# A change to a kernel

A Trainium2 kernel in Tile. Each change is traced through the code before it is run; then its result is given, and at the end why.

## The inputs

From the reference program:

~~~python
D_MODEL = 1024
BATCH = 1
SEQ = 2048
DEPTH = 1
HEAD_DIM = 64
N_Q_HEADS = 8
N_KV_HEADS = 2
GQA_GROUP = N_Q_HEADS // N_KV_HEADS
D_ATTN = N_Q_HEADS * HEAD_DIM
D_KV = N_KV_HEADS * HEAD_DIM
N_CONV_GROUPS = 8
D_CONV = D_MODEL - D_ATTN
D_MIX = D_ATTN + D_CONV
D_IN = D_ATTN + 2 * D_KV + 3 * D_CONV
WINDOW = 128
BLOCK = 128
CONV_WIDTH = 3
D_FF = 2816
ROPE_THETA = 10000.0
EPS = 1e-6
N_MOD = 6
kernel_name = "hybrid_swa_shortconv_convffn_adaln"
_drawn_inputs = setup_inputs
def setup_inputs(seed: int = 0) -> dict:
    key = jax.random.key(seed)
    ks = jax.random.split(key, 20)
    f32 = jnp.float32
    nrm = lambda k, shape, scale: (jax.random.normal(k, shape, f32) * scale)
    gain = lambda k, shape: 1.0 + 0.05 * jax.random.normal(k, shape, f32)
    L = DEPTH
    return {
        "x": jax.random.normal(ks[0], (BATCH, SEQ, D_MODEL), f32),
        "c": jax.random.normal(ks[1], (BATCH, D_MODEL), f32),
        "positions": jnp.arange(SEQ, dtype=jnp.int32)[None, :]
                     + jax.random.randint(ks[2], (BATCH, 1), 0, 4096, dtype=jnp.int32),
        "ada_w": nrm(ks[3], (L, D_MODEL, N_MOD * D_MODEL), 0.5 * D_MODEL ** -0.5),
        "ada_b": nrm(ks[4], (L, N_MOD * D_MODEL), 0.02),
        "norm1_g": gain(ks[5], (L, D_MODEL)),
        "w_in": nrm(ks[6], (L, D_MODEL, D_IN), D_MODEL ** -0.5),
        "b_in": nrm(ks[7], (L, D_IN), 0.02),
        "conv_w": nrm(ks[8], (L, CONV_WIDTH, D_CONV), CONV_WIDTH ** -0.5),
        "attn_sinks": nrm(ks[9], (L, N_Q_HEADS), 0.5),
        "out_norm_attn_g": gain(ks[10], (L, D_ATTN)),
        "out_norm_conv_g": gain(ks[11], (L, D_CONV)),
        "w_o": nrm(ks[12], (L, D_MIX, D_MODEL), D_MIX ** -0.5),
        "norm2_g": gain(ks[13], (L, D_MODEL)),
        "w_up": nrm(ks[14], (L, D_MODEL, 2 * D_FF), D_MODEL ** -0.5),
        "ffn_conv_w": nrm(ks[15], (L, CONV_WIDTH, D_FF), CONV_WIDTH ** -0.5),
        "ffn_conv_b": nrm(ks[16], (L, D_FF), 0.02),
        "w_down": nrm(ks[17], (L, D_FF, D_MODEL), D_FF ** -0.5),
        "final_norm_g": gain(ks[18], (D_MODEL,)),
    }
def setup_inputs(seed=0):
    import zlib
    import numpy as np
    out = dict(_drawn_inputs(seed))
    spreads = {}
    factors = {'b_in': 4.135,
     'attn_sinks': 8.0,
     'out_norm_attn_g': 5.268,
     'out_norm_conv_g': 5.306,
     'norm2_g': 3.662,
     'ffn_conv_b': 8.0}
    for name, (base, spread) in spreads.items():
        noise = np.random.default_rng([zlib.crc32(name.encode()), seed]).standard_normal(out[name].shape)
        drawn = base * np.exp(spread * noise) if base else spread * noise
        out[name] = __import__('jax').numpy.asarray(drawn.astype(out[name].dtype))
    for name, factor in factors.items():
        out[name] = (out[name] * factor).astype(out[name].dtype)
    return out
~~~

## The kernel

This version passes the check below.

~~~python
import contextlib
import concourse.bass as bass
import concourse.tile as tile
from concourse import mybir
from concourse.masks import make_identity
F32 = mybir.dt.float32
F32R = mybir.dt.float32r
I32 = mybir.dt.int32
AF = mybir.ActivationFunctionType
ALU = mybir.AluOpType
PSUM = bass.MemoryType.PSUM
DRAM = bass.MemoryType.DRAM
D = 1024
S = 2048
FF = 2816
NFF = FF // 128
T = 512
NQ = S // T
NB = T // 128
EPS = 1e-6
MAGIC = 12582912.0
INV2PI = 0.15915494309189535
PI_F = 3.1415925
TWO_PI = (6.28125, 0.00193023681640625, 5.066394805908203e-06, 3.968374517882012e-09)
INV_FREQ = [
    '0x1.0000000000000p+0', '0x1.7ff2220000000p-1', '0x1.1feb340000000p-1', '0x1.afd1360000000p-2',
    '0x1.43d1360000000p-2', '0x1.e5a8480000000p-3', '0x1.6c310e0000000p-3', '0x1.111aee0000000p-3',
    '0x1.99999a0000000p-4', '0x1.33281c0000000p-4', '0x1.ccab860000000p-5', '0x1.59742a0000000p-5',
    '0x1.030dc40000000p-5', '0x1.8486a00000000p-6', '0x1.235a720000000p-6', '0x1.b4f7e20000000p-7',
    '0x1.47ae140000000p-7', '0x1.eb73600000000p-8', '0x1.7089380000000p-8', '0x1.145cee0000000p-8',
    '0x1.9e7c6e0000000p-9', '0x1.36d21a0000000p-9', '0x1.d22a500000000p-10', '0x1.5d931c0000000p-10',
    '0x1.0624de0000000p-10', '0x1.8929180000000p-11', '0x1.26d42c0000000p-11', '0x1.ba2e4c0000000p-12',
    '0x1.4b96be0000000p-12', '0x1.f150280000000p-13', '0x1.74eea60000000p-13', '0x1.17a8e40000000p-13',
]
PACK = [('b_in', 18), ('g1n', 8), ('g2n', 8), ('gf', 8), ('ga', 4), ('gc', 4), ('cw', 12),
        ('fw', 3 * NFF), ('fb', NFF), ('ada_b', 48), ('sink', 8), ('freq', 1)]
OFF = {}
_o = 0
for _n, _w in PACK:
    OFF[_n] = _o
    _o += _w
NP = _o
def body(tc, xT, pos, pk_d, c_d, ada_d, w_in, w_o, w_up, w_dn, outT):
    nc = tc.nc
    with tc.tile_pool(name="cst", bufs=1) as cst, \
         tc.tile_pool(name="sb", bufs=1) as sb, \
         tc.tile_pool(name="ps", bufs=1, space=PSUM) as pp, \
         tc.tile_pool(name="dr", bufs=1, space=DRAM) as dr:
        build(nc, tc, cst, sb, pp, dr, xT, pos, pk_d, c_d, ada_d, w_in, w_o, w_up, w_dn, outT)
def build(nc, tc, cst, sb, pp, dr, xT, pos, pk_d, c_d, ada_d, w_in, w_o, w_up, w_dn, outT):
    act = nc.scalar.activation
    vec = nc.vector
    pool = nc.gpsimd
    dma = nc.sync.dma_start
    static = [True]
    def mm(*a, **k):
        i = nc.tensor.matmul(*a, **k)
        if static[0]:
            tc.keep_in_program_order(i)
    def transpose(*a):
        i = nc.tensor.transpose(*a)
        if static[0]:
            tc.keep_in_program_order(i)
    PBUFS = {'ps': 2, 'sc': 2, 'tr': 2, 'pv': 1}
    def ps_tile(tag='ps'):
        return pp.tile([128, 512], F32, tag=tag, name=tag, bufs=PBUFS[tag])
    def aux_tile():
        return pp.tile([128, 512], F32, tag="aux", name="aux", bufs=1)
    TAGS = {'h': (1024, 8), 'y': (1024, 8), 'qs': (1024, 4), 'pp': (1024, 2), 'pt': (512, 6),
            'wr': (1024, 3), 'wh': (1024, 2), 'wl': (1024, 2), 'xa': (512, 3), 'sq': (512, 2), 'st': (512, 2),
            'rq': (512, 4), 'cv': (512, 2), 'cz': (514, 2), 'xr': (512, 2),
            'ya': (2048, 1), 'yc': (2048, 1), 'kt': (2560, 1), 'vt': (1280, 1)}
    def t(tag, shape=None, dt=F32):
        n, bufs = TAGS[tag]
        return sb.tile(shape or [128, n], dt, tag=tag, name=tag, bufs=bufs)
    pk = cst.tile([128, NP], F32, name="pk")
    nc.scalar.dma_start(pk, pk_d)
    def col(name, i, n=1):
        return pk[:, OFF[name] + i:OFF[name] + i + n]
    ident = cst.tile([128, 128], F32, name="ident")
    make_identity(nc, ident)
    ones = cst.tile([128, 128], F32, name="ones")
    vec.memset(ones, 1.0)
    sel = [t('pt', [128, 4, 128]) for _ in range(2)]
    for c in range(2):
        for i in range(4):
            s_ = sel[c][:, :, 32 * i:32 * i + 32]
            src = ident.rearrange("p (b f) -> p b f", b=4)
            if c == 1 and i % 2 == 0:
                pool.tensor_scalar(out=s_, in0=src, scalar1=-1.0, scalar2=None, op0=ALU.mult)
            else:
                pool.tensor_copy(s_, src)
    mask = cst.tile([128, 256], F32, name="mask")
    vec.memset(mask, 0.0)
    pool.affine_select(out=mask, in_=mask, pattern=[[1, 256]], compare_op=ALU.is_ge, fill=-1e30,
                       base=-1, channel_multiplier=-1)
    pool.affine_select(out=mask, in_=mask, pattern=[[-1, 256]], compare_op=ALU.is_ge, fill=-1e30,
                       base=128, channel_multiplier=1)
    negs = col('sink', 0, 8)
    vec.tensor_scalar(out=negs, in0=negs, scalar1=-1.0, scalar2=None, op0=ALU.mult)
    fwh = col('fw', 0, 4 * NFF)
    vec.tensor_scalar(out=fwh, in0=fwh, scalar1=0.5, scalar2=None, op0=ALU.mult)
    zh = cst.tile([128, 4, 2], F32, name="zh")
    vec.memset(zh, 0.0)
    gh = cst.tile([128, NFF, 2], F32, name="gh")
    vec.memset(gh, 0.0)
    s1 = cst.tile([128, 8], F32, name="s1")
    sh1 = cst.tile([128, 8], F32, name="sh1")
    g1 = cst.tile([128, 8], F32, name="g1")
    s2 = cst.tile([128, 8], F32, name="s2")
    sh2 = cst.tile([128, 8], F32, name="sh2")
    g2 = cst.tile([128, 8], F32, name="g2")
    x1d = dr.tile([8, 128, S], F32, name="x1d")
    rpd = dr.tile([3, 128, 512], F32, name="rpd")
    cr = cst.tile([128, 1024], F32, name="cr")
    def load_c():
        dma(cr, c_d.broadcast_to([128, 1024]))
        th = t('y')
        act(th, cr, AF.Tanh, scale=0.5)
        CRP = 0
        if CRP:
            pool.tensor_tensor(out=th, in0=th, in1=cr, op=ALU.mult)
            pool.tensor_tensor(out=cr, in0=th, in1=cr, op=ALU.add)
        else:
            vec.scalar_tensor_tensor(out=cr, in0=th, scalar=1.0, in1=cr, op0=ALU.add, op1=ALU.mult)
    def ada_dot(raw, o):
        return vec.tensor_tensor_reduce(out=raw, in0=raw, in1=cr, op0=ALU.mult, op1=ALU.add, scale=0.5, scalar=0.0, accum_out=o)
    ON_POOL = (4, 5, 6, 7)
    LAG = 2
    TAB = 2
    XRP = ()
    def ada_in(j, spare):
        if j in (1, 6):
            kt = t('kt')
            parts = [kt[:, 0:1024], kt[:, 1024:2048]]
        elif j == 4:
            parts = [spare, t('vt')[:, 0:1024]]
        else:
            parts = [t('pp' if j in (0, 5) else 'qs') for _ in range(2)]
        for i, r in enumerate(parts):
            lastd[0] = tc.keep_in_program_order(dma(r, ada_d[(8, 0)[i] + j]))
        return parts
    tail_ = [None]
    lastd = [None]
    def pin(f):
        with tc.issue_after(tail_[0].ins) if tail_[0] is not None else contextlib.nullcontext():
            i = f()
        tail_[0] = i[0] if isinstance(i, tuple) else i
        return tail_[0]
    def ada_a(j, raw):
        pin(lambda: ada_dot(raw[0], s1[:, j:j + 1]))
        if j in ON_POOL:
            pool.tensor_tensor(out=raw[1], in0=raw[1], in1=cr, op=ALU.mult)
            act(raw[1], raw[1], AF.Copy, scale=0.5, accum_out=sh1[:, j:j + 1])
        vec.tensor_tensor(out=s1[:, j:j + 1], in0=s1[:, j:j + 1], in1=col('ada_b', 8 + j), op=ALU.add)
        vec.scalar_tensor_tensor(out=s1[:, j:j + 1], in0=s1[:, j:j + 1], scalar=1.0, in1=col('g1n', j),
                                 op0=ALU.add, op1=ALU.mult)
    def ada_b(j, raw):
        if j not in ON_POOL:
            pin(lambda: ada_dot(raw[1], sh1[:, j:j + 1]))
        vec.tensor_tensor(out=sh1[:, j:j + 1], in0=sh1[:, j:j + 1], in1=col('ada_b', j), op=ALU.add)
    def reduce_angle(a, kk, r, tmp=None):
        eng = vec if tmp is None else pool
        def once(dst, src):
            eng.tensor_scalar(out=kk, in0=src, scalar1=INV2PI, scalar2=MAGIC, op0=ALU.mult, op1=ALU.add)
            eng.tensor_scalar(out=kk, in0=kk, scalar1=-MAGIC, scalar2=None, op0=ALU.add)
            for i, p in enumerate(TWO_PI):
                s = src if i == 0 else dst
                if tmp is None:
                    vec.scalar_tensor_tensor(out=dst, in0=kk, scalar=-p, in1=s, op0=ALU.mult, op1=ALU.add)
                else:
                    pool.tensor_scalar(out=tmp, in0=kk, scalar1=-p, scalar2=None, op0=ALU.mult)
                    pool.tensor_tensor(out=dst, in0=tmp, in1=s, op=ALU.add)
        eng.tensor_scalar(out=a, in0=a, scalar1=col('freq', 0), scalar2=None, op0=ALU.mult)
        once(r, a)
        once(a, r)
        eng.tensor_scalar(out=a, in0=a, scalar1=PI_F, scalar2=-PI_F, op0=ALU.min, op1=ALU.max)
    def cos_of(a, eng):
        eng.tensor_tensor(out=a, in0=a, in1=a, op=ALU.mult)
        eng.tensor_scalar(out=a, in0=a, scalar1=-2.0, scalar2=1.0, op0=ALU.mult, op1=ALU.add)
    def rope_first():
        w = t('sq')
        ang, kk, r, cs_ = (w[:, 128 * i:128 * i + 128] for i in range(4))
        pos0 = t('cz', [128, 514], I32)[:, 0:128]
        for b in range(4):
            dma(pos0[32 * b:32 * b + 32], pos[0:1, 128 * b:128 * b + 128].broadcast_to([32, 128]))
        vec.tensor_copy(ang, pos0)
        reduce_angle(ang, kk, r)
        act(cs_, ang, AF.Sin, scale=0.5)
        act(r, ang, AF.Sin)
        cos_of(cs_, vec)
        yield
        cs = cst.tile([128, 2, 512], F32, tag="cs", name="cs")
        for c, src in enumerate((cs_, r)):
            p = ps_tile('tr')
            for b in range(4):
                mm(p[:, 128 * b:128 * b + 128], sel[c][:, b], src, start=True, stop=True)
            act(cs[:, c], p, AF.Copy)
        yield cs
    def rope_tables():
        posi = t('pt', dt=I32)
        for g in range(4):
            dma(posi[32 * g:32 * g + 32], pos[g:g + 1].broadcast_to([32, 512]))
        ya, yb = t('y'), t('y')
        ang, kk, r1, r3 = ya[:, 0:512], ya[:, 512:1024], yb[:, 0:512], yb[:, 512:1024]
        pool.tensor_copy(ang, posi)
        reduce_angle(ang, kk, r1, r3)
        act(r1, ang, AF.Sin)
        act(r3, ang, AF.Sin, scale=0.5)
        cos_of(r3, pool)
        pool.tensor_scalar(out=kk, in0=r1, scalar1=-1.0, scalar2=None, op0=ALU.mult)
        for i, a in enumerate((r3, r1, kk)):
            dma(rpd[i], a)
    def ada_rest(i, c):
        dst, base = ((g1, 16), (sh2, 24), (s2, 32), (g2, 40))[i]
        for m in (2 * c, 2 * c + 1):
            raw = t('wr')
            dma(raw, ada_d[base + m])
            ada_dot(raw, dst[:, m:m + 1])
        o = dst[:, 2 * c:2 * c + 2]
        vec.tensor_tensor(out=o, in0=o, in1=col('ada_b', base + 2 * c, 2), op=ALU.add)
        if i == 2:
            vec.scalar_tensor_tensor(out=o, in0=o, scalar=1.0, in1=col('g2n', 2 * c, 2), op0=ALU.add, op1=ALU.mult)
    def rstd_cols(s, n, name='r4', bufs=2):
        m = s.shape[-1] // 128
        p = aux_tile()
        for c in range(m):
            mm(p[:, 2 * c:2 * c + 2], s[:, c * 128:(c + 1) * 128], ones[:, 0:2], start=True, stop=True)
        v = p[:, 0:2 * m:2]
        r = cst.tile([128, m], F32, tag=name, name=name, bufs=bufs)
        q = cst.tile([128, m], F32, tag='q4', name='q4', bufs=2)
        act(r, v, AF.Sqrt, scale=1.0 / n)
        vec.reciprocal(r, r)
        vec.tensor_tensor(out=q, in0=r, in1=r, op=ALU.mult)
        vec.scalar_tensor_tensor(out=q, in0=v, scalar=-0.5 / n, in1=q, op0=ALU.mult, op1=ALU.mult)
        vec.scalar_tensor_tensor(out=r, in0=q, scalar=1.5, in1=r, op0=ALU.add, op1=ALU.mult)
        return r
    diag = [None]
    def spread(r4, tag='st'):
        m = r4.shape[-1]
        g = t('sq')[:, 0:128 * m]
        diag[0] = vec.tensor_tensor(out=g.rearrange("p (m t) -> p m t", m=m), in0=ident.unsqueeze(1).to_broadcast([128, m, 128]),
                          in1=r4.unsqueeze(2).to_broadcast([128, m, 128]), op=ALU.mult)
        p = aux_tile()[:, 0:128 * m]
        mm(p, ones, g, start=True, stop=True)
        r = t(tag)[:, 0:128 * m]
        act(r, p, AF.Copy)
        return r
    class SumSq:
        def __init__(self, n):
            self.s = None
            self.n = n
            self.i = 0
        def add(self, src):
            if self.i == 0:
                self.s = t('st')
                self.r = None
                act(self.s, src, AF.Square)
            else:
                q = t('sq')
                act(q, src, AF.Square)
                vec.scalar_tensor_tensor(out=self.s, in0=q, scalar=EPS * self.n / 128 if self.i == 1 else 0.0,
                                         in1=self.s, op0=ALU.add, op1=ALU.add)
            self.i += 1
        def cols(self):
            self.r = rstd_cols(self.s, self.n)
        def rstd(self):
            if self.r is None:
                self.cols()
            return spread(self.r)
    def split(hi, lo, src, lo_eng):
        act(hi, src, AF.Copy)
        return lo_eng.tensor_tensor(out=lo, in0=src, in1=hi.bitcast(F32), op=ALU.subtract)
    def weights(src, tags=('wh', 'wl'), raw=None, hold=False):
        if raw is None:
            raw = t('wr')
        i = dma(raw, src)
        if hold:
            tc.keep_in_program_order(i)
        hi = t(tags[0], dt=F32R)
        lo = t(tags[1], dt=F32R)
        split(hi, lo, raw, pool)
        return hi, lo
    def mm3(p, w, k, a_hi, a_lo, first, last):
        wh = w[0][:, k * 128:(k + 1) * 128]
        wl = w[1][:, k * 128:(k + 1) * 128]
        mm(p, wh, a_hi, start=first, stop=False)
        mm(p, wh, a_lo, start=False, stop=False)
        mm(p, wl, a_hi, start=False, stop=last)
    lohi = (slice(0, 64), slice(64, 128))
    prev_k = [None]
    prev_v = [None]
    def norm1_stats(q):
        ss = SumSq(D)
        for k in range(8):
            xt = t('xa')
            i = dma(xt, xT[k][:, q * T:(q + 1) * T])
            if k == 0:
                tc.keep_in_program_order(i)
            ss.add(xt)
        return ss
    def norm1(q, r):
        h = []
        for k in range(8):
            xt = t('xa')
            dma(xt, xT[k][:, q * T:(q + 1) * T])
            vec.tensor_tensor(out=xt, in0=xt, in1=r, op=ALU.mult)
            act(xt, xt, AF.Identity, scale=s1[:, k:k + 1], bias=sh1[:, k:k + 1])
            hk = t('h', dt=F32R)
            split(hk[:, 0:T], hk[:, T:2 * T], xt, vec)
            h.append(hk)
        return h
    def start():
        ss = SumSq(D)
        xs = []
        CPOS = 3
        for k in range(8):
            xt = t(('rq', 'cv', 'cv', 'xr', 'xa', 'xr', 'xa', 'xa')[k])
            dma(xt, xT[k][:, 0:T])
            if k == CPOS:
                load_c()
            ss.add(xt)
            xs.append(xt)
        order = (4, 0, 1, 5, 2, 3)
        ps = {j: ps_tile(tg) for j, tg in zip(order, ('ps', 'ps', 'sc', 'sc', 'pv', 'tr'))}
        w = {}
        h = []
        done = {j: 0 for j in order}
        big = [t(tg) for tg in ('ya', 'yc')]
        spare = [b[:, 1024 * i:1024 * i + 1024] for b in big for i in range(2)]
        raws = {}
        SEQ = 'a0 w0 w1 w2 a1 w3 w4 a2 w5 a3 a4 a5 a6 a7'
        seq = SEQ.split()
        raw_w = [None, None, None] + spare[:3]
        def load(upto):
            while seq:
                s = seq.pop(0)
                i = int(s[1])
                if s[0] == 'a':
                    raws[i] = ada_in(i, spare[3])
                    if i == upto:
                        break
                else:
                    w[order[i]] = weights(w_in[order[i]], ('wh', 'wl') if i < 2 else ('y', 'y'), raw_w[i], True)
        load(1)
        los = []
        WARM = (0, 3, 4)
        def warm(n):
            if n:
                p = ps_tile('tr')
                for _ in range(n):
                    mm(p[:, 0:256], ones, mask, start=True, stop=True)
        warm(WARM[0])
        ss.cols()
        warm(WARM[1])
        r = ss.rstd()
        tail_[0] = diag[0]
        warm(WARM[2])
        ada_a(0, raws[0])
        ada_b(0, raws.pop(0))
        def feed(upto, tiles):
            for j in tiles:
                for kk in range(done[j], upto):
                    mm3(ps[j], w[j], kk, h[kk][:, 0:T], h[kk][:, T:2 * T], kk == 0, kk == 7)
                done[j] = upto
        AVAIL = 1, 1, 1, 2, 2, 3
        for k in range(8):
            if k + 2 < 8:
                load(k + 2)
            xt = xs[k]
            pin(lambda: vec.tensor_tensor(out=xt, in0=xt, in1=r, op=ALU.mult))
            act(xt, xt, AF.Identity, scale=s1[:, k:k + 1], bias=sh1[:, k:k + 1])
            hk = t('h', dt=F32R)
            ORD = 0
            if k + 1 < 8:
                ada_a(k + 1, raws[k + 1])
            if ORD and k + 1 < 8:
                ada_b(k + 1, raws.pop(k + 1))
            los.append(pin(lambda: split(hk[:, 0:T], hk[:, T:2 * T], xt, vec)))
            if not ORD and k + 1 < 8:
                ada_b(k + 1, raws.pop(k + 1))
            h.append(hk)
            feed(k, [j for i, j in enumerate(order) if AVAIL[i] <= k])
        GK = 3
        tab = rope_first()
        with tc.issue_after(los[GK].ins):
            next(tab)
        feed(8, order)
        return h, ps, next(tab)
    def steps(h, j, out):
        w = weights(w_in[j])
        p = ps_tile()
        for k in range(8):
            mm3(p, w, k, h[k][:, 0:T], h[k][:, T:2 * T], k == 0, k == 7)
            if k < 7:
                yield
        out(p)
        yield
    def evac_bias(p, j, tag):
        o = t(tag)
        act(o, p, AF.Identity, bias=col('b_in', j))
        return o
    def rope(raw, cs, mode=0):
        m = [pool if mode >> i & 1 else vec for i in range(3)]
        sw = t('sq')
        for i in range(4):
            dma(sw[32 * i:32 * i + 32], raw[32 * (i ^ 1):32 * (i ^ 1) + 32])
        m[0].tensor_tensor(out=raw, in0=raw, in1=cs[:, 0], op=ALU.mult)
        m[1].tensor_tensor(out=sw, in0=sw, in1=cs[:, 1], op=ALU.mult)
        m[2].tensor_tensor(out=raw, in0=raw, in1=sw, op=ALU.add)
        return raw
    def fdma(o, i):
        dma(o.bitcast(F32), i.bitcast(F32))
    RK = (2, 0, 0, 0)
    RQ = ((0, 0, 0, 0),) * 4
    SQ = ((0, 0, 1, 1),) + ((0, 0, 0, 0),) * 3
    class Attn:
        def __init__(self, q):
            self.q = q
            if q == 0:
                self.cs = cs0
            else:
                self.cs = cst.tile([128, 2, 512], F32, tag="cs", name="cs")
                for i in range(4):
                    for c, a in enumerate((0, 2 if i % 2 == 0 else 1)):
                        dma(self.cs[32 * i:32 * i + 32, c], rpd[a][32 * q:32 * q + 32])
            self.qs = [None] * 4
            self.P = {}
            self.pts = {}
            self.ya = None
        def k_out(self, p):
            kr = rope(evac_bias(p, 4, 'rq'), self.cs, RK[self.q])
            kt = self.kt = t('kt', [128, 2, 2, 640], F32R)
            for kv in range(2):
                own, oth = lohi[kv], lohi[1 - kv]
                split(kt[own, kv, 0, 128:640], kt[own, kv, 1, 128:640], kr[own], vec)
                act(kt[oth, kv, 0, 128:640], kr[own], AF.Copy)
                vec.tensor_tensor(out=kt[oth, kv, 1, 128:640], in0=kr[own], in1=kt[own, kv, 0, 128:640].bitcast(F32),
                                  op=ALU.subtract)
            if self.q > 0:
                fdma(kt[:, :, :, 0:128], prev_k[0])
            if self.q < NQ - 1:
                prev_k[0] = cst.tile([128, 2, 2, 128], F32R, tag="hk", name="hk")
                fdma(prev_k[0], kt[:, :, :, 512:640])
        def q_out(self, j):
            def f(p):
                qr = rope(evac_bias(p, j, 'rq'), self.cs, RQ[self.q][j])
                qt = self.qs[j] = t('qs', [128, 2, 512], F32R)
                for hh in range(2):
                    own, oth = lohi[hh], lohi[1 - hh]
                    split(qt[own, hh], qt[oth, hh], qr[own], pool if SQ[self.q][j] else vec)
            return f
        def v_out(self, p):
            self.vr = evac_bias(p, 5, 'rq')
        def v_fin(self):
            vt = self.vt = t('vt', [128, 5, 2, 2, 64], F32R)
            p = ps_tile('tr')
            for b in range(NB):
                transpose(p[:, b * 128:(b + 1) * 128], self.vr[:, b * 128:(b + 1) * 128], ident)
            pv = p.rearrange("p (b k d) -> p b k d", b=4, k=2)
            act(vt[:, 1:5, :, 0], pv, AF.Copy)
            vec.tensor_tensor(out=vt[:, 1:5, :, 1], in0=pv, in1=vt[:, 1:5, :, 0].bitcast(F32), op=ALU.subtract)
            if self.q > 0:
                fdma(vt[:, 0], prev_v[0])
            if self.q < NQ - 1:
                prev_v[0] = cst.tile([128, 2, 2, 64], F32R, tag="hv", name="hv")
                fdma(prev_v[0], vt[:, 4])
        def geo(self, g):
            kv, b = divmod(g, NB)
            first = self.q == 0 and b == 0
            return kv, b, 128 if first else 256, 128 if first else 128 * b
        def scores(self, g):
            kv, b, nk, k0 = self.geo(g)
            msk = mask[:, 256 - nk:]
            P = self.P[g] = t('pp', [128, 4, 256])
            mx, nm, den, es = (cst.tile([128, 4], F32, tag=n, name=n, bufs=2) for n in ('mx', 'nm', 'den', 'es'))
            for half in range(2):
                p = ps_tile('sc')
                for hh in range(2):
                    hd = kv * 4 + half * 2 + hh
                    lhs = self.qs[hd // 2][:, hd % 2, b * 128:(b + 1) * 128]
                    o = p[:, hh * 256:hh * 256 + nk]
                    for c in range(2):
                        mm(o, lhs, self.kt[:, kv, c, k0:k0 + nk], start=(c == 0), stop=(c == 1))
                for hh in range(2):
                    i = half * 2 + hh
                    vec.tensor_tensor_reduce(out=P[:, i, 0:nk], in0=p[:, hh * 256:hh * 256 + nk], in1=msk,
                                             op0=ALU.add, op1=ALU.max,
                                             scale=1.0, scalar=-3.0e38, accum_out=mx[:, i:i + 1])
            vec.scalar_tensor_tensor(out=nm, in0=mx, scalar=-0.125, in1=negs[:, kv * 4:kv * 4 + 4],
                                     op0=ALU.mult, op1=ALU.min)
            vec.tensor_tensor(out=es, in0=nm, in1=negs[:, kv * 4:kv * 4 + 4], op=ALU.subtract)
            for i in range(4):
                act(P[:, i, 0:nk], P[:, i, 0:nk], AF.Exp, bias=nm[:, i:i + 1], scale=0.125,
                    accum_out=den[:, i:i + 1])
            act(es, es, AF.Exp)
            vec.tensor_tensor(out=den, in0=den, in1=es, op=ALU.add)
            vec.reciprocal(den, den)
            for i in range(4):
                vec.tensor_scalar(out=P[:, i, 0:nk], in0=P[:, i, 0:nk], scalar1=den[:, i:i + 1], scalar2=None,
                                  op0=ALU.mult)
        def trans(self, g):
            kv, b, nk, k0 = self.geo(g)
            P = self.P.pop(g)
            self.pts[g] = []
            for kb in range(nk // 128):
                p = ps_tile('tr')
                for i in range(4):
                    transpose(p[:, i * 128:(i + 1) * 128], P[:, i, kb * 128:(kb + 1) * 128], ident)
                hi = t('pt', dt=F32R)
                lo = t('pt', dt=F32R)
                split(hi, lo, p, vec)
                self.pts[g].append((hi, lo))
        def pv(self, g):
            kv, b, nk, k0 = self.geo(g)
            pts = self.pts.pop(g)
            p = ps_tile('pv')
            for kb, pt in enumerate(pts):
                vs = self.vt[:, k0 // 128 + kb, kv].rearrange("p a d -> p (a d)")
                for i in range(2):
                    mm(p, vs, pt[i], start=(kb == 0 and i == 0), stop=(kb == len(pts) - 1 and i == 1))
            if self.ya is None:
                self.ya = t('ya', [128, 4, 512])
            sh = t('pt')
            own, oth = lohi[kv], lohi[1 - kv]
            act(sh[own], p[oth], AF.Copy)
            vec.tensor_tensor(out=self.ya[own, :, b * 128:(b + 1) * 128],
                              in0=p[own].rearrange("p (j t) -> p j t", j=4),
                              in1=sh[own].rearrange("p (j t) -> p j t", j=4), op=ALU.add)
    def conv_steps(q, h, yc, ss):
        for j in range(4):
            with tc.issue_after(tail_[0].ins) if q == 0 and j == 0 else contextlib.nullcontext(), \
                 tc.issue_after(lastd[0].ins) if q == 0 and j == 0 else contextlib.nullcontext():
                ada_rest(q, j)
            res = {}
            z = t('cz')
            vec.tensor_copy(z[:, 0:2], zh[:, j])
            def xs_out(p):
                res['xs'] = evac_bias(p, 14 + j, 'cv')
            def gb_out(p):
                vec.scalar_tensor_tensor(out=z[:, 2:], in0=p, scalar=col('b_in', 6 + j), in1=res['xs'],
                                         op0=ALU.add, op1=ALU.mult)
                vec.tensor_copy(zh[:, j], z[:, 512:514])
                cv = res['cv'] = t('cv')
                vec.tensor_scalar(out=cv, in0=z[:, 0:512], scalar1=col('cw', j), scalar2=None, op0=ALU.mult)
                for i in (1, 2):
                    vec.scalar_tensor_tensor(out=cv, in0=z[:, i:i + 512], scalar=col('cw', 4 * i + j), in1=cv,
                                             op0=ALU.mult, op1=ALU.add)
            def gc_out(p):
                vec.scalar_tensor_tensor(out=yc[:, j], in0=p, scalar=col('b_in', 10 + j), in1=res['cv'],
                                         op0=ALU.add, op1=ALU.mult)
            yield from steps(h, 14 + j, xs_out)
            if j == 3:
                for i in range(3):
                    ss.add(yc[:, i])
            yield from steps(h, 6 + j, gb_out)
            yield from steps(h, 10 + j, gc_out)
        ss.add(yc[:, 3])
    def group_split(y, gname, r):
        out = []
        for j in range(4):
            vec.scalar_tensor_tensor(out=y[:, j], in0=y[:, j], scalar=col(gname, j), in1=r,
                                     op0=ALU.mult, op1=ALU.mult)
            o = t('y', dt=F32R)
            split(o[:, 0:T], o[:, T:2 * T], y[:, j], vec)
            out.append(o)
        return out
    def out_half(ps, part, dp, ys, hook=None):
        w = weights(w_o[dp, part])
        for dd in range(2):
            if dd == 1 and hook is not None:
                hook()
            for k in range(4):
                mm3(ps[2 * dp + dd], w, 4 * dd + k, ys[k][:, 0:T], ys[k][:, T:2 * T],
                    part == 0 and k == 0, part == 1 and k == 3)
    def out_res(q, p, d, ss):
        tok = slice(q * T, (q + 1) * T)
        xr = t('xr')
        dma(xr, xT[d][:, tok])
        vec.scalar_tensor_tensor(out=xr, in0=p, scalar=g1[:, d:d + 1], in1=xr, op0=ALU.mult, op1=ALU.add)
        dma(x1d[d][:, tok], xr)
        ss.add(xr)
    r2 = [None] * NQ
    def norm2_store(q, ss):
        r2[q] = rstd_cols(ss.s, D, f'n2{q}', 1)
    def run(gen):
        for _ in gen:
            pass
    def chain(*gens):
        for g in gens:
            yield from g
    def norm2_steps(hf, h2):
        rb = []
        for b in range(2):
            rb.append(spread(r2[2 * hf + b]))
        xtags = ('xa', 'xa', 'xa', 'pt', 'pt') if hf == 0 else ('xr', 'xr', 'sq', 'sq')
        for k in range(8):
            if k < 7:
                tg = 'h' if k < 4 else 'qs' if k < 6 else 'pp'
                hi = t(tg, dt=F32R)
                lo = t(tg, dt=F32R)
                hb = [(hi[:, b * T:(b + 1) * T], lo[:, b * T:(b + 1) * T]) for b in range(2)]
            else:
                hb = [(t('pt', dt=F32R), t('pt', dt=F32R)) for b in range(2)]
            h2.append(hb)
            for b in range(2):
                xt = t(xtags[(2 * k + b) % len(xtags)])
                c0 = (2 * hf + b) * T
                dma(xt, x1d[k][:, c0:c0 + T])
                vec.tensor_tensor(out=xt, in0=xt, in1=rb[b], op=ALU.mult)
                act(xt, xt, AF.Identity, scale=s2[:, k:k + 1], bias=sh2[:, k:k + 1])
                split(hb[b][0], hb[b][1], xt, vec if hf == 0 and k % 2 else pool)
                yield
    h, ps0, cs0 = start()
    ss2 = None
    for q in range(NQ):
        A = Attn(q)
        yc = t('yc', [128, 4, 512])
        ssc = SumSq(D // 2)
        conv = conv_steps(q, h, yc, ssc)
        if q == 0:
            A.k_out(ps0[4])
            A.q_out(0)(ps0[0])
            A.q_out(1)(ps0[1])
            A.v_out(ps0[5])
            A.q_out(2)(ps0[2])
            A.q_out(3)(ps0[3])
            fill = conv
            LP0 = (24, 10), (2, 2, 1), (8, 6)
            lead, per, post = LP0
        else:
            run(steps(h, 4, A.k_out))
            run(steps(h, 0, A.q_out(0)))
            norm2_store(q - 1, ss2)
            run(steps(h, 1, A.q_out(1)))
            run(steps(h, 5, A.v_out))
            fill = chain(steps(h, 2, A.q_out(2)), steps(h, 3, A.q_out(3)), conv)
            LP1 = (10, 14), (3, 3, 2), (10, 6)
            lead, per, post = LP1
        def adv(n):
            for _ in range(n):
                next(fill, None)
        adv(lead[0])
        A.scores(0)
        adv(6)
        A.v_fin()
        adv(lead[1] - 6)
        n = 2 * NB
        for g in range(n + 1):
            if g < n - 1:
                A.scores(g + 1)
            adv(per[0])
            if q == 0 and g == TAB:
                rope_tables()
            if g == 5 and q < NQ - 1:
                ss1 = norm1_stats(q + 1)
            if g == 8 and q < NQ - 1:
                ss1.cols()
            if g > 0:
                A.pv(g - 1)
                adv(per[1])
            if g < n:
                A.trans(g)
                adv(per[2])
        ssa = SumSq(D // 2)
        for j in range(4):
            ssa.add(A.ya[:, j])
        adv(post[0])
        ssa.cols()
        adv(post[1])
        ya8 = group_split(A.ya, 'ga', ssa.rstd())
        run(fill)
        ps = [ps_tile(tg) for tg in ('ps', 'ps', 'sc', 'sc', 'tr', 'tr')]
        out_half(ps, 0, 0, ya8)
        ssc.cols()
        yc8 = []
        out_half(ps, 0, 1, ya8, hook=lambda: yc8.extend(group_split(yc, 'gc', ssc.rstd())))
        if q < NQ - 1:
            r1 = ss1.rstd()
        out_half(ps, 0, 2, ya8)
        if q < NQ - 1:
            h = norm1(q + 1, r1)
        else:
            h2 = []
            run(norm2_steps(0, h2))
        ss2 = SumSq(D)
        for dp in range(4):
            if dp == 3:
                ps += [ps_tile(tg) for tg in ('pv', 'ps')]
                out_half(ps, 0, 3, ya8)
            out_half(ps, 1, dp, yc8)
            for d in (2 * dp, 2 * dp + 1):
                out_res(q, ps[d], d, ss2)
    static[0] = True
    def up_steps(j, h2, blocks, res, f=None, mixed=False):
        w = weights(w_up[j])
        fh, fl = f or (t('y', dt=F32R), t('y', dt=F32R))
        res.append((fh, fl))
        pgs = [ps_tile('sc') for b in blocks]
        us = []
        def gate_out(b, p):
            G = t('cz')
            vec.tensor_copy(G[:, 0:2], gh[:, j])
            act(G[:, 2:], p, AF.Copy)
            vec.tensor_copy(gh[:, j], G[:, 512:514])
            u = t('xa')
            act(u, p, AF.Identity, scale=fwh[:, 2 * NFF + j:2 * NFF + j + 1],
                bias=fwh[:, 3 * NFF + j:3 * NFF + j + 1])
            for i in (0, 1):
                vec.scalar_tensor_tensor(out=u, in0=G[:, i:i + 512],
                                         scalar=fwh[:, i * NFF + j:i * NFF + j + 1], in1=u,
                                         op0=ALU.mult, op1=ALU.add)
            th = t('cv')
            act(th, u, AF.Tanh)
            vec.scalar_tensor_tensor(out=u, in0=th, scalar=1.0, in1=u, op0=ALU.add, op1=ALU.mult)
            us.append(u)
        def val_out(b, p, u):
            sl = slice(b * T, (b + 1) * T)
            vec.tensor_tensor(out=u, in0=u, in1=p, op=ALU.mult)
            split(fh[:, sl], fl[:, sl], u, vec)
        if mixed:
            wv = weights(w_up[NFF + j])
            pvs = [ps_tile('tr') for b in blocks]
            for k in range(8):
                for ww, pp_ in ((w, pgs), (wv, pvs)):
                    for b, p in zip(blocks, pp_):
                        mm3(p, ww, k, h2[k][b][0], h2[k][b][1], k == 0, k == 7)
                        yield
            for b, p in zip(blocks, pgs):
                gate_out(b, p)
            for b, p, u in zip(blocks, pvs, us):
                val_out(b, p, u)
            return
        for b, p in zip(blocks, pgs):
            for k in range(8):
                mm3(p, w, k, h2[k][b][0], h2[k][b][1], k == 0, k == 7)
                if k == 7:
                    gate_out(b, p)
                yield
        w = weights(w_up[NFF + j])
        for i, b in enumerate(blocks):
            p = ps_tile('tr')
            for k in range(8):
                mm3(p, w, k, h2[k][b][0], h2[k][b][1], k == 0, k == 7)
                if k == 7:
                    val_out(b, p, us[i])
                yield
    def down_weights(j):
        return weights(w_dn[j], ('y', 'y'))
    nd = [0]
    def down_ps(n=T):
        nd[0] += 1
        return ps_tile(('ps', 'ps', 'pv')[nd[0] % 3])[:, 0:n]
    def down_mm(p, fw, d, b, c0, n, first, last):
        sl = slice(b * T + c0, b * T + c0 + n)
        for i, ((fh, fl), w) in enumerate(fw):
            wh, wl = (a[:, d * 128:(d + 1) * 128] for a in w)
            mm(p, wh, fh[:, sl], start=(first and i == 0), stop=False)
            mm(p, wh, fl[:, sl], start=False, stop=False)
            mm(p, wl, fh[:, sl], start=False, stop=(last and i == len(fw) - 1))
    def down_acc(p, d, acc, b, c0, n):
        a = acc[b][d][:, c0:c0 + n]
        vec.scalar_tensor_tensor(out=a, in0=p, scalar=g2[:, d:d + 1], in1=a, op0=ALU.mult, op1=ALU.add)
        return a
    def downs(fw, acc, blocks=(0, 1)):
        for b in blocks:
            for d in range(8):
                p = down_ps()
                down_mm(p, fw, d, b, 0, T, True, True)
                down_acc(p, d, acc, b, 0, T)
                yield
    def weave(a, na, b, nb, lead):
        done = 0
        for i in range(na):
            next(a, None)
            want = max(0, i + 1 - lead) * nb // (na - lead)
            while done < want:
                next(b, None)
                done += 1
        run(a)
        run(b)
    def store(a, d, r, col0, n, on_pool=False, q=None):
        if on_pool:
            act(a, a, AF.Copy, scale=col('gf', d))
            pool.tensor_tensor(out=a, in0=a, in1=r, op=ALU.mult)
        else:
            vec.scalar_tensor_tensor(out=a, in0=a, scalar=col('gf', d), in1=r, op0=ALU.mult, op1=ALU.mult)
        (q or dma)(outT[d][:, col0:col0 + n], a)
    def final_steps(hf, b, acc, on_pool=False):
        ss = SumSq(D)
        for d in range(8):
            ss.add(acc[b][d])
        yield
        r = rstd_cols(ss.s, D)
        yield
        r = spread(r)
        yield
        for d in range(8):
            store(acc[b][d], d, r, (2 * hf + b) * T, T, on_pool)
            yield
    def acc_tiles():
        yb = [t(tg, [128, 4, 512]) for tg in ('ya', 'yc', 'kt')]
        rq = [t('rq') for _ in range(4)]
        return [[yb[d // 4][:, d % 4] for d in range(8)], [yb[2][:, d] if d < 4 else rq[d - 4] for d in range(8)]]
    def load_acc(hf, b, acc):
        for d in range(8):
            c0 = (2 * hf + b) * T
            dma(acc[b][d], x1d[d][:, c0:c0 + T])
    last = NFF - 2
    acc = acc_tiles()
    for b in range(2):
        load_acc(0, b, acc)
    res = []
    run(up_steps(0, h2, (0, 1), res))
    norm2_store(NQ - 1, ss2)
    wd = down_weights(0)
    for j in range(1, NFF - 1):
        d = downs([(res[-1], wd)], acc)
        weave(up_steps(j, h2, (0, 1), res), 32, d, 16, 4)
        wd = down_weights(j)
    d = downs([(res[-1], wd)], acc)
    h2n = []
    n2 = norm2_steps(1, h2n)
    u = up_steps(NFF - 1, h2, (0, 1), res, mixed=True)
    for i in range(32):
        next(u, None)
        if i % 2 == 1:
            next(n2, None)
        if i >= 2 and i % 2 == 0:
            next(d, None)
    run(u)
    run(d)
    run(n2)
    h2 = h2n
    wd = down_weights(NFF - 1)
    d = downs([(res[-1], wd)], acc)
    weave(up_steps(0, h2, (0, 1), res), 32, d, 16, 12)
    wd = down_weights(0)
    u = up_steps(1, h2, (0, 1), res)
    fin = [final_steps(0, b, acc) for b in range(2)]
    for i in range(32):
        if i in (1, 10, 16):
            next(fin[0])
        if i == 17:
            run(fin[0])
            load_acc(1, 0, acc)
        if i == 18:
            next(fin[1])
        next(u, None)
    run(u)
    d = downs([(res[-2], wd)], acc)
    wd = down_weights(1)
    d = chain(d, downs([(res[-1], wd)], acc))
    u = up_steps(2, h2, (0, 1), res)
    for i in range(32):
        if i in (9, 14):
            next(fin[1])
        if i == 15:
            run(fin[1])
            load_acc(1, 1, acc)
        next(u, None)
        for _ in range(1 if 7 <= i < 15 else 2 if i >= 21 else 0):
            next(d, None)
    run(u)
    run(d)
    wd = down_weights(2)
    d = downs([(res[-1], wd)], acc)
    for j in range(3, last):
        weave(up_steps(j, h2, (0, 1), res), 32, d, 16, 4)
        wd = down_weights(j)
        d = downs([(res[-1], wd)], acc)
    weave(chain(up_steps(last, h2, (0,), res), up_steps(last + 1, h2, (0,), res)), 32, d, 16, 4)
    fs = res[-2:]
    fw = [(fs[0], down_weights(last)), (fs[1], down_weights(last + 1))]
    weave(up_steps(last, h2, (1,), res, fs[0]), 16, downs(fw, acc, (0,)), 8, 8)
    fin = final_steps(1, 0, acc, True)
    u = up_steps(last + 1, h2, (1,), res, fs[1])
    for i in range(16):
        if i in (1, 11, 15):
            next(fin, None)
        next(u, None)
    run(u)
    run(fin)
    n = T // 2
    NPE = (3, 3)
    POOL0 = (6, 7)
    POOL1 = (2, 5)
    def piece(i, lead, hooks):
        c0 = i * n
        sq = t('st')[:, 0:n]
        tot = (aux_tile() if i == 0 else ps_tile('pv'))[:, 0:n]
        parts = []
        todo = []
        pl = [ps_tile(tg)[:, 0:n] for tg in ('ps', 'ps', 'sc', 'sc', 'tr', 'pv')[:lead]]
        for d in range(lead):
            down_mm(pl[d], fw[:1], d, 1, c0, n, True, False)
        for d in range(8):
            if d in hooks:
                hooks[d]()
            if d < lead:
                p = pl[d]
                down_mm(p, fw[1:], d, 1, c0, n, False, True)
            else:
                p = ps_tile(('ps', 'ps', 'sc', 'tr')[d % 4])[:, 0:n]
                down_mm(p, fw, d, 1, c0, n, True, True)
            a = down_acc(p, d, acc, 1, c0, n)
            parts.append(a)
            if d == 0:
                act(sq, a, AF.Square)
                continue
            q = t('sq')[:, 0:n]
            act(q, a, AF.Square)
            if d < 8 - NPE[i]:
                vec.scalar_tensor_tensor(out=sq, in0=q, scalar=EPS * D / 128 if d == 1 else 0.0, in1=sq,
                                         op0=ALU.add, op1=ALU.add)
                if d == 7 - NPE[i]:
                    todo.append(sq)
            else:
                todo.append(q)
                if len(todo) > 2:
                    mm(tot, ones, todo[len(todo) - 3], start=(len(todo) == 3), stop=False)
        return tot, todo, parts
    def close(tot, todo):
        m = max(0, len(todo) - 2)
        for i in range(m, len(todo)):
            mm(tot, ones, todo[i], start=(i == 0), stop=(i == len(todo) - 1))
    def rstd_wide(v):
        r = t('cv')[:, 0:n]
        q = t('cv')[:, 0:n]
        act(r, v, AF.Sqrt, scale=1.0 / D)
        vec.reciprocal(r, r)
        vec.tensor_tensor(out=q, in0=r, in1=r, op=ALU.mult)
        vec.scalar_tensor_tensor(out=q, in0=v, scalar=-0.5 / D, in1=q, op0=ALU.mult, op1=ALU.mult)
        vec.scalar_tensor_tensor(out=r, in0=q, scalar=1.5, in1=r, op0=ALU.add, op1=ALU.mult)
        return r
    tot, todo, parts = piece(0, 6, {})
    HK = 2
    tot1, todo1, parts1 = piece(1, 0, {HK: lambda: close(tot, todo)})
    close(tot1, todo1)
    r = rstd_wide(tot)
    for d in range(8):
        store(parts[d], d, r, 3 * T, n, d in POOL0)
    r = rstd_wide(tot1)
    for d in range(8):
        store(parts1[d], d, r, 3 * T + n, n, d in POOL1, nc.scalar.dma_start if d % 2 else None)
def pack_inputs(i):
    import numpy as np
    f = np.float32
    g = {k: np.asarray(v) for k, v in i.items()}
    def cols(v):
        return np.ascontiguousarray(v.reshape(-1, 128).T)
    head = np.arange(64)
    perm = np.concatenate([np.concatenate([j * 64 + head, (4 + j) * 64 + head]) for j in range(4)])
    pk = np.concatenate([
        cols(g['b_in'][0]), cols(g['norm1_g'][0]), cols(g['norm2_g'][0]), cols(g['final_norm_g']),
        cols(g['out_norm_attn_g'][0][perm]), cols(g['out_norm_conv_g'][0]),
        cols(g['conv_w'][0]), cols(g['ffn_conv_w'][0]), cols(g['ffn_conv_b'][0]), cols(g['ada_b'][0]),
        np.broadcast_to(g['attn_sinks'][0][None], (128, 8)),
        np.tile(np.array([float.fromhex(v) for v in INV_FREQ], f), 4)[:, None],
    ], axis=1)
    assert pk.shape == (128, NP)
    def stat(w):
        K, N = w.shape
        return np.ascontiguousarray(w.reshape(K // 128, 128, N // 128, 128).transpose(2, 1, 0, 3)).reshape(
            N // 128, 128, K)
    w_o = g['w_o'][0]
    w_o = np.concatenate([w_o[:512][perm], w_o[512:]], axis=0)
    w_o = w_o.reshape(2, 4, 128, 4, 2, 128).transpose(3, 0, 2, 4, 1, 5).reshape(4, 2, 128, 1024)
    a = dict(
        xT=g['x'][0].T.reshape(8, 128, S),
        pos=g['positions'].reshape(4, 512),
        pk=pk, c=g['c'], ada=g['ada_w'][0].T.reshape(48, 128, 1024),
        w_in=stat(g['w_in'][0]), w_o=w_o, w_up=stat(g['w_up'][0]),
        w_dn=g['w_down'][0].reshape(NFF, 128, D),
    )
    return {k: np.ascontiguousarray(v) for k, v in a.items()}
def kernel(**inputs):
    import numpy as np
    import concourse.bacc as bacc
    from concourse.bass_utils import run_bass_kernel_spmd
    arrays = pack_inputs(inputs)
    nc = bacc.Bacc("TRN2", target_bir_lowering=False, num_devices=1)
    args = [nc.dram_tensor(n, a.shape, mybir.dt.from_np(a.dtype), kind="ExternalInput").ap()
            for n, a in arrays.items()]
    outT = nc.dram_tensor("outT", (8, 128, S), F32, kind="ExternalOutput").ap()
    with tile.TileContext(nc, schedule_with_timeline_sim=True) as tc:
        body(tc, *args, outT)
    r = run_bass_kernel_spmd(nc, [arrays], core_ids=[0])
    y = r.results[0]["outT"].reshape(D, S)
    return np.ascontiguousarray(y.T).reshape(1, S, D)
~~~

## The check

Each version is built for the chip and then run in the instruction-level simulator with its race detector on. The run must end, and the outputs must be finite and agree with the reference within bounds. A version can fail by a data race, a semaphore race, a deadlock, NaN or inf, wrong values, a read of memory that it has not written, or a refusal by the build. The simulator fills memory that was never written with NaN and refuses most reads of bytes that still belong to an earlier tile. Tile gives a tile its slot at its first write; tiles of one tag take their slots in the order in which the code first writes them, while other ready work may be reordered; a deadlock over slots is found when the kernel is built. The race detector takes semaphore waits and drains, with what follows from them, as order. Queue order serves between TensorE's matmuls and transposes, except in the row-tile case below; on another engine it does not order a compute instruction's write after an earlier compute instruction's read, whatever the distance. It also counts as data races, when nothing orders them, two engines on one PSUM bank and 32-partition quadrant, reads included; two matmuls from different row tiles of one tiling mode into one bank and quadrant; and two Pool instructions in which different Q7 cores both read or both write the same 16 partitions, the cores being counted from each operand's start partition. A wait on an engine's compute instruction covers its earlier compute instructions. Most reads of SBUF or PSUM bytes last written under another tensor's name are refused, padding included.

## Change 1, to the kernel above

~~~diff
--- before.py
+++ after.py
@@ -226,7 +226,9 @@
         p = aux_tile()
         for c in range(m):
             mm(p[:, 2 * c:2 * c + 2], s[:, c * 128:(c + 1) * 128], ones[:, 0:2], start=True, stop=True)
-        v = p[:, 0:2 * m:2]
+        return rstd_of(p[:, 0:2 * m:2], n, name, bufs)
+    def rstd_of(v, n, name='r4', bufs=2):
+        m = v.shape[-1]
         r = cst.tile([128, m], F32, tag=name, name=name, bufs=bufs)
         q = cst.tile([128, m], F32, tag='q4', name='q4', bufs=2)
         act(r, v, AF.Sqrt, scale=1.0 / n)
@@ -692,6 +694,7 @@
             for d in (2 * dp, 2 * dp + 1):
                 out_res(q, ps[d], d, ss2)
     static[0] = True
+    tanh_ = [None]
     def up_steps(j, h2, blocks, res, f=None, mixed=False):
         w = weights(w_up[j])
         fh, fl = f or (t('y', dt=F32R), t('y', dt=F32R))
@@ -711,7 +714,7 @@
                                          scalar=fwh[:, i * NFF + j:i * NFF + j + 1], in1=u,
                                          op0=ALU.mult, op1=ALU.add)
             th = t('cv')
-            act(th, u, AF.Tanh)
+            tanh_[0] = act(th, u, AF.Tanh)
             vec.scalar_tensor_tensor(out=u, in0=th, scalar=1.0, in1=u, op0=ALU.add, op1=ALU.mult)
             us.append(u)
         def val_out(b, p, u):
@@ -880,6 +883,8 @@
             next(fin, None)
         next(u, None)
     run(u)
+    with tc.issue_after(tanh_[0].ins):
+        act(cst.tile([128, 1], F32, name="pre"), ones[:, 0:1], AF.Sqrt)
     run(fin)
     n = T // 2
     NPE = (3, 3)
@@ -888,7 +893,7 @@
     def piece(i, lead, hooks):
         c0 = i * n
         sq = t('st')[:, 0:n]
-        tot = (aux_tile() if i == 0 else ps_tile('pv'))[:, 0:n]
+        tot = aux_tile() if i == 0 else ps_tile('pv')
         parts = []
         todo = []
         pl = [ps_tile(tg)[:, 0:n] for tg in ('ps', 'ps', 'sc', 'sc', 'tr', 'pv')[:lead]]
@@ -908,7 +913,7 @@
             if d == 0:
                 act(sq, a, AF.Square)
                 continue
-            q = t('sq')[:, 0:n]
+            q = t('sq' if d < 8 - NPE[i] else 'pt')[:, 0:n]
             act(q, a, AF.Square)
             if d < 8 - NPE[i]:
                 vec.scalar_tensor_tensor(out=sq, in0=q, scalar=EPS * D / 128 if d == 1 else 0.0, in1=sq,
@@ -917,30 +922,26 @@
                     todo.append(sq)
             else:
                 todo.append(q)
-                if len(todo) > 2:
-                    mm(tot, ones, todo[len(todo) - 3], start=(len(todo) == 3), stop=False)
         return tot, todo, parts
     def close(tot, todo):
-        m = max(0, len(todo) - 2)
-        for i in range(m, len(todo)):
-            mm(tot, ones, todo[i], start=(i == 0), stop=(i == len(todo) - 1))
-    def rstd_wide(v):
-        r = t('cv')[:, 0:n]
-        q = t('cv')[:, 0:n]
-        act(r, v, AF.Sqrt, scale=1.0 / D)
-        vec.reciprocal(r, r)
-        vec.tensor_tensor(out=q, in0=r, in1=r, op=ALU.mult)
-        vec.scalar_tensor_tensor(out=q, in0=v, scalar=-0.5 / D, in1=q, op0=ALU.mult, op1=ALU.mult)
-        vec.scalar_tensor_tensor(out=r, in0=q, scalar=1.5, in1=r, op0=ALU.add, op1=ALU.mult)
-        return r
+        for c in range(n // 128):
+            for i, x in enumerate(todo):
+                mm(tot[:, 2 * c:2 * c + 2], x[:, c * 128:(c + 1) * 128], ones[:, 0:2],
+                   start=(i == 0), stop=(i == len(todo) - 1))
+        return rstd_of(tot[:, 0:n // 64:2], D)
     tot, todo, parts = piece(0, 6, {})
-    HK = 2
-    tot1, todo1, parts1 = piece(1, 0, {HK: lambda: close(tot, todo)})
-    close(tot1, todo1)
-    r = rstd_wide(tot)
+    HK = 5
+    r4 = []
+    tot1, todo1, parts1 = piece(1, 0, {HK: lambda: r4.append(close(tot, todo))})
+    R0 = 0
+    if R0:
+        r = spread(r4[0], 'cv')
+    s4 = close(tot1, todo1)
+    if not R0:
+        r = spread(r4[0], 'cv')
     for d in range(8):
         store(parts[d], d, r, 3 * T, n, d in POOL0)
-    r = rstd_wide(tot1)
+    r = spread(s4, 'cv')
     for d in range(8):
         store(parts1[d], d, r, 3 * T + n, n, d in POOL1, nc.scalar.dma_start if d % 2 else None)
 def pack_inputs(i):
~~~

### Trace

1. The diff in order.
- `rstd_cols` keeps its matmuls and hands `p[:, 0:2 * m:2]` to a new `rstd_of`, which allocates `r4`/`q4` from `cst`.
- `tanh_` records the instruction of `act(th, u, AF.Tanh)`.
- A new `cst` tile `pre` [128,1] is written by a Sqrt inside `tc.issue_after`.
- `tot` in `piece` is now the whole `aux` or `pv` tile.
- `q` for d ≥ 5 comes from tag `pt`; d = 1..4 stays on `sq`.
- The running matmuls into `tot` are gone.
- `close` builds two column groups in one bank and returns `rstd_of`.
- `rstd_wide` is removed, the hook moves from d = 2 to d = 5, and `spread(..., 'cv')` supplies the row factors.

2. Refactored `rstd_cols`. With s of 512 columns, m = 4 and the slice 0:8:2 has 4 columns, so `v.shape[-1]` = 4. `norm2_store` passes `f'n2{q}'` and 1 positionally, and both reach `rstd_of`. The first call comes from `start()`, run after both functions are defined. Same instructions, same order, same tags: nothing changes for the earlier callers.

3. Warm-up Sqrt. Does `tanh_[0]` hold an instruction at that point? The last `up_steps(last + 1, h2, (1,), ...)` calls `gate_out` at k = 7, the eighth of its 16 yields, so yes. The value is the return of an activation without `accum_out`; `pin` unwraps tuples only from calls that may return one, and `.ins` is used likewise on vector results. The printed lines do not show the activation's return type directly. Both instructions are on the Scalar engine and the tanh is traced first, so the edge points backwards and forms no cycle. `ones` was memset at the start; `pre` is written whole and read by nobody. Sqrt and Tanh live in different table sets; per the Trainium skill's ScalarE page the compiler back end places a load before each activation that needs one, so the Copy activations after it are safe.

4. Space, in bytes per partition. The `sb` tags sum in words: h 8192, y 8192, qs 4096, pp 2048, pt 3072, wr 3072, wh 2048, wl 2048, xa 1536, sq 1024, st 1024, rq 2048, cv 1024, cz 1028, xr 1024, ya 2048, yc 2048, kt 2560, vt 1280 = 49412 words = 197648 B, plus 48 B for padding two cz slots to 32. The `cst` tiles: pk 207 columns → 832, ident 512, ones 512, mask 1024, zh 32, gh 192, six modulation tiles 192, cr 4096, cs 4096, hk 2048, hv 1024, r4 64, q4 64, four n2 128, mx/nm/den/es 256 = 15072. Total before: 212768. `pre` adds 32, giving 212800 against about 208 KiB. It fits, with little left. The new r4 and q4 tiles of [128,2] stay below the padded 32 B slot.

5. `todo` per piece. NPE = 3, so d < 5 accumulates: d = 0 squares into `st`, d = 1..4 add `sq` tiles, and at d = 4 `sq` is appended. d = 5, 6, 7 append a `pt` tile each. `todo` has 4 entries covering 8 feature chunks, each once. EPS * D / 128 is added once per partition at d = 1; 128 partitions summed give EPS * D. The sum is complete.

6. `pt` slots: 6. Before the pieces, the live ones are at most the four of `norm2_steps(1)` at k = 7 (hi and lo for two blocks); their last readers are k = 7 matmuls of the last `up_steps` calls, already issued ahead of `piece(0)`. Piece 0 then takes three and piece 1 three, six in all. Could a seventh be needed? None is allocated after. Piece 0's tiles are read by the close at d = 5 of piece 1, before piece 1's own `pt` writes. No slot wait turns back on itself.

7. `st` slots: 2. `final_steps(1, 0)` used one for the sum and one for the spread row; both are finished once its stores run. Piece 0 holds one until its close, piece 1 the other. Later spreads use `cv`, so a third `st` is never asked for while both are held.

8. PSUM. `aux` has one buffer. Piece 0's `tot` gets its slot at its first write, in the hook; no other aux tile is first written between. `rstd_of` reads it with Sqrt and with the vector product, then `spread(r4[0])` may take the bank. Is `pv` free for `tot1`? Its last holder was `pl[5]` of piece 0, evacuated by `down_acc` at d = 5. `close(tot1, todo1)` writes it at the end. The down matmuls of piece 1 use ps, ps, sc, tr only. TensorE order of the hook: it waits for q7 of piece 0, whose producing matmuls precede it. No deadlock there.

9. Groups in one bank. c = 0: four matmuls into columns 0:2, start at i = 0, stop at i = 3. c = 1: columns 2:4, start again. The PSUM page of the Trainium skill says first_mm clears bits over the whole bank but not data. Group 0 is already complete, so its sums survive. Interleaving would break it, but the loop finishes c = 0 first and `mm` keeps program order.

10. Shapes. `x[:, c*128:(c+1)*128]` is 128 × 128 fp32 stationary within the 256 written columns; moving is `ones[:, 0:2]`. Output row = token, so `tot[:, 0:4:2]` is [128,2], columns 0 and 2, both written. `rstd_of` with D gives 1/sqrt by the same Newton step.

11. `spread(r4[0], 'cv')`: m = 2, g is 256 columns of diagonals, `ones` broadcasts them; output column c*128+t equals r4[t, c], matching token order in `c0 = i * n`. The result is [128,256], as `store` needs. `cv` has two slots: the first row serves piece 0's stores, the second piece 1's. `r4` has two slots: r4[0] and s4 stay live together, and the earlier r4 of `fin` was consumed by its spread. `sq` diagonals reuse slots whose vector readers are done.

12. Pool stores read `a` and `r` in SBUF, legal. Removed matmuls carried no wait another line needs, since Tile generates them. The riskiest new accesses are the second start in `tot`'s bank, closed by the c-outer loop with program order, and the narrow SBUF margin, closed by the byte total. The forecast is that the version runs and agrees with the reference.

Verdict before the run: it passes the check (chance of passing: 92 in 100).

### Result

The version passed the check.

## Why change 1 passed

A near version deadlocked:

~~~text
DeadlockException: Deadlock detected!
Tile sq_17607 (needed by I-17608, InstActivation from kernel.py::917) is waiting for a slot of tag 'sq' (without tag= or offset=, a tile's tag is its name) of pool 'sb' (bufs=2); all of that tag's slots are held by sq_17587, sq_17597.
If the tiles on a line above must be live at the same time, raise bufs= for their tag or give some of them another tag.
  line 987, in kernel: with tile.TileContext(nc, schedule_with_timeline_sim=True) as tc:
~~~

From that version to this one:

~~~diff
--- before.py
+++ after.py
@@ -914,5 +914,5 @@
                 act(sq, a, AF.Square)
                 continue
-            q = t('sq')[:, 0:n]
+            q = t('sq' if d < 8 - NPE[i] else 'pt')[:, 0:n]
             act(q, a, AF.Square)
             if d < 8 - NPE[i]:
~~~

The place most likely to break is slot lifetime. The new `close` runs `for c in range(n // 128)` outside `for i, x in enumerate(todo)`, with two values of c. `mm` keeps program order, so c = 0 reads the squares of d = 5, 6 and 7 before c = 1 reads those of d = 5 and 6 again. All three must therefore be live together. Piece 0's `close` is also deferred to `HK = 5` of piece 1.

The near version took all of them from `sq`, which has two slots. Its message fits this: `sq_17607` waits while `sq_17587` and `sq_17597` hold both; likely these are d = 7, 5 and 6 of piece 0. The d = 7 square needs a slot, the slot needs the c = 1 read, and that read sits behind the c = 0 read of d = 7.

`t('sq' if d < 8 - NPE[i] else 'pt')` breaks the cycle. `pt` has six slots, and each piece takes three. The squares of d = 1 to 4 stay on `sq`, each freed by its vector add. The old code read each square once, in order, so the d = 5 slot could be freed before the d = 7 matmul. The rule comes from the code, the stated slot behaviour and the message. The near build gave no program for a chip.

The trace in hindsight. Step 6 decided it: three `pt` tiles per piece, six slots, and piece 0's close ahead of piece 1's `pt` writes. Recounting step 4 gives the same figures: 197648 + 48 + 15072 = 212768, then 212800 of about 208 KiB. The trace never stated why two `sq` slots would fail, and step 12 ranked the second `start` and the space margin above this slot count. Step 3 rested in part on the activation's return type, which is not printed; the pass settles that, the space fit and the absence of a slot cycle.

To carry over. When a matmul reduction over a list of tiles is put inside an outer column loop kept in program order, count every list tile as live at once and compare that with the slots of its tag.
